# A change to a kernel

A Trainium2 kernel in raw Bass. Each change is traced through the code before it is run; then its result is given, and at the end why.

## The inputs

From the reference program:

~~~python
D_MODEL = 1024
BATCH = 1
SEQ = 256
DEPTH = 4
CHUNK = 64
N_MIXERS = 3
HEAD_DIM = 64
N_HEADS = D_MODEL // HEAD_DIM
D_FF = -(-8 * D_MODEL // (3 * 256)) * 256
RMS_EPS = 1e-6
ROPE_THETA = 10000.0
RW_DECAY_LORA = max(32, int(round(1.8 * D_MODEL ** 0.5 / 32)) * 32)
RW_AAA_LORA = max(32, int(round(1.8 * D_MODEL ** 0.5 / 32)) * 32)
RW_MV_LORA = max(32, int(round(1.3 * D_MODEL ** 0.5 / 32)) * 32)
RW_GATE_LORA = max(32, int(round(0.6 * D_MODEL ** 0.8 / 32)) * 32)
RW_GN_EPS = HEAD_DIM * 1e-5
SB_QBLOCK = 128
DS_TOPK_MAX = 256
DS_IDX_HEADS = 8
DS_IDX_DIM = 64
DS_QBLOCK = CHUNK
DS_IN_WIDTH = 3 * D_MODEL + DS_IDX_HEADS * DS_IDX_DIM + DS_IDX_DIM + DS_IDX_HEADS
N_RWKV = (DEPTH + 2) // 3
N_SB = (DEPTH + 1) // 3
N_DSA = DEPTH // 3
DEPTH_2 = 2
GRID_W = 64
CTX_LEN = 256
EPS = 1e-6
N_MOD = 9
D_FF_2 = 2816
CONV_A_W = 256
CONV_A_K = 3
SGU_W = 256
SGU_GROUPS = 4
SGU_GROUP_W = SGU_W // SGU_GROUPS
CHUNK_2 = 128
DA_HEADS = 4
DA_HEAD_DIM = 64
CONF_W = 256
def setup_inputs(seed=0):
    out = dict(first_inputs(seed))
    for name, value in second_inputs(seed + 1).items():
        if name != "x":
            out[name + "_2"] = value
    return out
def setup_inputs(seed=0):
    import zlib
    import numpy as np
    out = dict(_drawn_inputs(seed))
    spreads = {}
    factors = {'norm_mix': 3.098,
     'norm_ffn': 3.861,
     'rw_w1': 8.0,
     'rw_w2': 8.0,
     'rw_a0': 3.478,
     'rw_v0': 8.0,
     'rw_v1': 3.573,
     'rw_v2': 3.525,
     'rw_k_k': 5.325,
     'rw_k_a': 3.224,
     'rw_ln_w': 7.197,
     'rw_ln_b': 7.513,
     'ds_q_norm': 8.0,
     'ds_k_norm': 8.0,
     'norm_g_2': 4.588,
     'sgu_b_2': 56.1,
     'lam_p_2': 3.077,
     'subln_g_2': 200.0,
     'conf_db_2': 64.0,
     'conf_ln_g_2': 200.0,
     'conf_ln_b_2': 200.0,
     'final_g_2': 23.686}
    for name, (base, spread) in spreads.items():
        noise = np.random.default_rng([zlib.crc32(name.encode()), seed]).standard_normal(out[name].shape)
        drawn = base * np.exp(spread * noise) if base else spread * noise
        out[name] = jnp.asarray(drawn.astype(out[name].dtype))
    for name, factor in factors.items():
        out[name] = (out[name] * factor).astype(out[name].dtype)
    return out
~~~

## The kernel

This version passes the check below. Parts that the changes do not touch are left out, as marked.

~~~python
from contextlib import ExitStack, contextmanager
import numpy as np
import concourse.bass as bass
import concourse.mybir as mybir
F32 = mybir.dt.float32
F32R = mybir.dt.float32r
ACT = mybir.ActivationFunctionType
ALU = mybir.AluOpType
AX_X = mybir.AxisListType.X
P = 128
S = 256
TT = S // P
D = 1024
C = D // P
H = 16
DH = 64
# ... lines 17 to 25 left out
GN_EPS = DH * 1e-5
# ... lines 27 to 30 left out
RING = 4
KPAN = 8
D2 = 2
N_MOD = 9
# ... lines 35 to 57 left out
    def after(self, eng, sem, n=1):
        have = self.at(eng, sem) + n
        self.start(eng, sem, have)
        if (sem, name_of(eng)) in self.turns:
            i, per = self.turns[sem, name_of(eng)]
            assert have > 0
            return i * per + have
        return have if have > 0 else None
# ... lines 66 to 72 left out
        for sem, k in per.items():
# ... lines 74 to 77 left out
    def __init__(self, name, steps, panels, tokens_out=False, direct=False, by_chunk=False):
        self.name, self.steps, self.panels = name, steps, panels
# ... lines 80 to 93 left out
    return Projection(name, C, [(w, 0, 0, 1, 0, operand)], by_chunk=True)
# ... lines 95 to 133 left out
    for lv in range(6):
# ... lines 135 to 139 left out
    at, cols, n = {}, [], 0
    for name, a in parts.items():
        a = np.asarray(a, np.float32)
        at[name] = (n, a.shape[1])
# ... lines 144 to 147 left out
    rows, at, n = [], {}, 0
# ... lines 149 to 151 left out
        at[name] = n
# ... lines 153 to 156 left out
    rows, at, n = [], {}, 0
    for name, k in (("conv_a_w_2", CA_K * D2), ("conf_dw_2", CF_K * D2), ("conf_db_2", D2),
                    ("conf_ln_g_2", D2), ("conf_ln_b_2", D2)):
        at[name] = n
# ... lines 161 to 163 left out
def build(nc, a, out, CONST_AT):
# ... lines 165 to 171 left out
    with ExitStack() as ctx:
        place = [-(-nc.sbuf_base // 64) * 64]
        def sb(name, cols, dt=F32, at=None):
            off = place[0] if at is None else at
            t = nc.alloc_sbuf_tensor_at(name, [P, cols], dt, offset=off)
            if at is None:
                place[0] += -(-cols * 4 // 64) * 64
            return t
        def sem(name):
            return ctx.enter_context(nc.semaphore(name))
        def v3(t, n=S):
            return t[:, :].rearrange("p (c t) -> p c t", t=n)
        SLOT = KPAN * P
        AW = S + 64
        raw = [sb(f"raw{i}", SLOT) for i in range(RING)]
        whi = [sb(f"whi{i}", SLOT, F32R) for i in range(RING)]
        wlo = [sb(f"wlo{i}", SLOT, F32R) for i in range(RING)]
        ada_raw = [sb(f"ada_raw{i}", SLOT, at=place[0] - (2 * RING - i) * SLOT * 4) for i in range(2 * RING)]
        X = sb("X", C * S)
        CTX = sb("CTX", C * S)
        place[0] += 192
        a_at = place[0]
        AH, AL = sb("AH", C * AW, F32R), sb("AL", C * S, F32R)
        VEC = sb("VEC", C * AW, at=a_at)
        place[0] += 64
        cst = sb("cst", sum(n for _, n in CONST_AT.values()))
# ... lines 198 to 204 stand in the diff
        hid = sb("hid", S)
        place[0] += (64 - place[0]) % 256
        w_at = []
        W = []
# ... lines 209 to 213 left out
        OUTH = sb("OUTH", C * S, F32R, at=w_at[7])
        OUTL = sb("OUTL", C * S, F32R, at=w_at[8])
# ... lines 216 to 224 left out
        bank = [ctx.enter_context(nc.psum_tensor(f"bank{i}", [P, 512], F32)) for i in range(8)]
        def const(name):
            o, n = CONST_AT[name]
            return cst[:, o:o + n]
        VEC_v, VEC2_v = v3(VEC, AW)[:, :, AW - NV:AW], v3(VEC2, NV2)
        def vec(name, row, c):
            return VEC_v[:, c, VAT[name] + row:VAT[name] + row + 1]
# ... lines 232 to 234 left out
        after, repeat = counts.after, counts.repeat
        const_landed = sem("const_landed")
        rows_landed = sem("rows_landed")
        x_rows_landed = sem("x_rows_landed")
        rows2_landed = sem("rows2_landed")
        const_rest_landed = sem("const_rest_landed")
# ... lines 241 to 246 stand in the diff
        ada_landed = [sem(f"ada_landed{i}") for i in range((ADA_SETS - 1) * RING)]
        hi_ready = sem("hi_ready")
        lo_ready = sem("lo_ready")
        panels_done = sem("panels_done")
        bank_free = sem("bank_free")
        operand_ready = sem("operand_ready")
# ... lines 253 to 266 left out
        dve_step = sem("dve_step")
        act_step = sem("act_step")
        out_landed = sem("out_landed")
        head_in = sem("head_in")
        head_sums = sem("head_sums")
        head_taken = sem("head_taken")
        root_ready = sem("root_ready")
# ... lines 274 to 277 left out
        lora_taken = sem("lora_taken")
# ... lines 279 to 317 left out
        hi_part = sem("hi_part")
# ... lines 319 to 349 left out
        OUT = (v3(OUTH), v3(OUTL))
        HID = (v3(HH), v3(HL))
        BR = (v3(BRH), v3(BRL))
        G = {}
# ... lines 354 to 364 left out
        for layer in range(DEPTH):
# ... lines 366 to 429 left out
        def load_panel(sp, g, s, slot, k=0):
# ... lines 431 to 462 left out
        def sp_panels(sp, name):
# ... lines 464 to 466 left out
            def step(s, j):
                for k in range(g.pps):
                    slot = (g.p0 + j * g.pps + k) % RING
# ... lines 470 to 478 left out
        def pool_panels(pool, name):
            g = G[name]
            def step(s, j):
                for k, (_, _, _, nk, _, _) in enumerate(g.panels):
                    slot = (g.p0 + j * g.pps + k) % RING
# ... lines 484 to 488 left out
        def act_round(act, g, q):
            slot, n = (g.p0 + q) % RING, g.panels[q % g.pps][3] * g.width
            act.wait_ge(raw_landed[slot], after(act, raw_landed[slot], 16))
            act.activation(whi[slot][:, 0:n], raw[slot][:, 0:n], ACT.Copy).then_inc(hi_ready, 1)
# ... lines 493 to 533 left out
        def act_high_parts(act, name, until):
            f = FFN[name]
            for c in range(high_made[0], until):
# ... lines 537 to 549 left out
                if c == C - 1:
                    act.activation(SQLAST[:, :], xc, ACT.Square).then_inc(last_square, 1)
            high_made[0] = max(high_made[0], until)
        def dve_low_parts(dve, name, until):
            only_squares = FFN[name].gain is None
            for c in range(low_made[0], min(until, C - 1) if only_squares else until):
                dve.wait_ge(hi_part, after(dve, hi_part))
                if not only_squares:
                    dve.tensor_tensor(AL_v[:, c, :], SCALED, AH_v[:, c, 0:S], ALU.subtract).then_inc(operand_ready, 1)
                if c == 0:
                    dve.tensor_copy(SQSUM[:, :], SQUARE).then_inc(scaled_taken, 1)
                elif c < C - 1:
                    done = scaled_taken if c < C - 2 else partial_squares
                    dve.wait_ge(scaled_taken, after(dve, scaled_taken))
                    dve.tensor_tensor(SQSUM[:, :], SQUARE, SQSUM[:, :], ALU.add).then_inc(done, 1)
# ... lines 565 to 589 left out
        def act_squares(act, x, until):
            for c in range(squared[0], until):
                o = slice(c * S, (c + 1) * S)
                act.activation(W[8][:, o], x[:, o], ACT.Square).then_inc(squares_ready, 1)
            squared[0] = max(squared[0], until)
        def pe_panels(pe, name, fills=1, by_hand=False, chunked=False, chunk_ready=operand_ready, after_first=None):
            g = G[name]
            known = [0]
            if not chunked:
                pe.wait_ge(operand_ready, after(pe, operand_ready, fills))
# ... lines 600 to 603 left out
            def tokens_step(s, j):
                for k, (_, _, k0, nk, _, (oh, ol)) in enumerate(g.panels):
                    slot = (g.p0 + j * g.pps + k) % RING
                    pe.wait_ge(lo_ready, after(pe, lo_ready))
                    for tt in range(TT):
                        if k == 0:
                            free_bank()
                        ps = bank[(g.t0 + j * g.tiles + tt) % RING][:, 0:g.width]
                        for c in range(nk):
                            wh, wl = (t[slot][:, c * g.width:(c + 1) * g.width] for t in (whi, wlo))
# ... lines 614 to 617 left out
                    mm.then_inc(panels_done, 1)
            def step(s, j):
# ... lines 620 to 622 left out
                for k, (_, _, k0, nk, tile, (oh, ol)) in enumerate(g.panels):
                    slot = (g.p0 + j * g.pps + k) % RING
                    ps = bank[(g.t0 + j * g.tiles + tile) % RING]
                    if tile not in started:
                        free_bank()
                    pe.wait_ge(lo_ready, after(pe, lo_ready))
                    last_panel = tile not in [x[4] for x in g.panels[k + 1:]]
                    for c in range(nk):
                        if chunked and isinstance(s, int) and s == 0 and k0 + c == known[0]:
                            pe.wait_ge(chunk_ready, after(pe, chunk_ready))
                            known[0] += 1
                        wh, wl = (t[slot][:, c * P:(c + 1) * P] for t in (whi, wlo))
                        for n, (w, o) in enumerate(((wh, oh), (wh, ol), (wl, oh))):
                            mm = pe.matmul(ps[:, 0:o.shape[2]], w, o[:, k0 + c, :], start=tile not in started and c == n == 0,
                                           stop=last_panel and c == nk - 1 and n == 2)
                    started.add(tile)
                    mm.then_inc(panels_done, 1)
                    if after_first and isinstance(s, int) and s == k == 0:
                        after_first()
            if by_hand:
# ... lines 643 to 648 stand in the diff
                dve.wait_ge(panels_done, after(dve, panels_done, g.pps))
                take(s, j, [bank[(g.t0 + j * g.tiles + t) % RING] for t in range(g.tiles)])
            if by_hand:
                return lambda s: step(s, s % g.body)
            steps_of(dve, g, {panels_done: g.body * g.pps, **{k: v * g.body for k, v in (per or {}).items()}}, step)
            dve.wait_ge(bank_free, tiles_of(name))
        def take_copy(dve, dst, scale=None):
            def take(s, j, banks):
                o = dst[:, bass.ds(s * S, S)]
                if scale is None:
                    dve.tensor_copy(o, banks[0][:, 0:S]).then_inc(bank_free, 1)
                else:
                    dve.tensor_scalar(o, banks[0][:, 0:S], scale, None, ALU.mult).then_inc(bank_free, 1)
# ... lines 662 to 667 left out
        def take_residual(dve, x, gate=None):
            def take(s, j, banks):
                o = x[:, bass.ds(s * S, S)]
                if gate is None:
                    dve.tensor_tensor(o, o, banks[0][:, 0:S], ALU.add).then_inc(bank_free, 1)
                else:
                    dve.scalar_tensor_tensor(o, banks[0][:, 0:S], gate[:, bass.ds(s, 1)], o,
                                                          ALU.mult, ALU.add).then_inc(bank_free, 1)
            return take
        def split(dve, src, dst=None):
            hi, lo = dst or A
            n = src.shape[1] // S
            src = src[:, :].rearrange("p (c t) -> p c t", t=S)
            dve.tensor_copy(hi[:, 0:n], src).then_inc(dve_step, 1)
            dve.wait_ge(dve_step, after(dve, dve_step))
            dve.tensor_tensor(lo[:, 0:n], src, hi[:, 0:n], ALU.subtract).then_inc(operand_ready, 1)
            dve.wait_ge(operand_ready, after(dve, operand_ready))
        def act_norm(act, x, h=None, shift=None):
# ... lines 686 to 688 left out
            act.activation(STD[:, :], bank[4][:, 0:S], ACT.Sqrt, bias=eps[:, 0:1], scale=1.0 / D).then_inc(std_ready, 1)
            if h is None:
                return
            for c in range(C):
                o, i = AH_v[:, c, 0:S], h[:, c * S:(c + 1) * S]
                act.wait_ge(h_ready, after(act, h_ready))
                if shift:
                    act.activation(o, i, ACT.Identity, bias=shift(c)).then_inc(hi_part, 1)
                else:
                    act.activation(o, i, ACT.Copy).then_inc(hi_part, 1)
# ... lines 699 to 703 left out
        def dve_norm(dve, x, gain, h, shift=None, to_operand=True):
# ... lines 705 to 707 left out
            def rest(c):
                o = slice(c * S, (c + 1) * S)
                dve.wait_ge(h_ready, after(dve, h_ready))
                dve.wait_ge(hi_part, after(dve, hi_part))
# ... lines 712 to 715 left out
                op.then_inc(operand_ready, 1)
# ... lines 717 to 723 left out
            if to_operand:
                rest(C - 2)
                rest(C - 1)
                dve.wait_ge(operand_ready, after(dve, operand_ready, C))
# ... lines 728 to 738 left out
        def act_ffn(act, name):
# ... lines 740 to 742 left out
            def gate(s, j, k):
                if k == 0 and isinstance(s, int) and s == 0:
                    act.wait_ge(sums_ready, after(act, sums_ready))
                    act.activation(STD[:, :], bank[4][:, 0:S], ACT.Sqrt, bias=eps[:, 0:1], scale=1.0 / D).then_inc(std_ready, 1)
# ... lines 747 to 763 left out
        def pe_ffn_down(pe, name, by_hand=False):
            return pe_panels(pe, f"{name}.down", chunked=True, chunk_ready=hidden_ready, by_hand=by_hand)
        def dve_ffn(dve, name):
# ... lines 767 to 769 left out
            dve.wait_ge(operand_ready, after(dve, operand_ready, C))
# ... lines 771 to 775 left out
            def step(s, j):
                banks = [bank[(g.t0 + j * g.tiles + t) % RING] for t in range(g.tiles)]
                b = j % 2
                dve.wait_ge(panels_done, after(dve, panels_done))
# ... lines 780 to 782 left out
                dve.wait_ge(panels_done, after(dve, panels_done))
# ... lines 784 to 797 left out
                dve.tensor_tensor(HL[:, o], hidden, HH[:, o], ALU.subtract).then_inc(hidden_ready, 1)
# ... lines 799 to 802 left out
        def pe_heads(pe, mat, src, chunks=C, first=4):
            pe.wait_ge(head_in, after(pe, head_in))
            for c in range(chunks):
                mm = pe.matmul(bank[first + c // 2][:, (c % 2) * S:(c % 2 + 1) * S], mat, src[:, c * S:(c + 1) * S],
                               start=True, stop=True)
                if c % 2 or c == chunks - 1:
                    mm.then_inc(head_sums, 1)
        def dve_heads(dve, take, chunks=C, first=4):
            for c in range(0, chunks, 2):
                dve.wait_ge(head_sums, after(dve, head_sums))
                n = min(2, chunks - c) * S
                op = take(slice(c * S, c * S + n), bank[first + c // 2][:, 0:n])
            return op
        def act_inverse_root(act, t):
            act.activation(t, t, ACT.Ln).then_inc(act_step, 1)
            act.wait_ge(act_step, after(act, act_step))
            act.activation(t, t, ACT.Exp, scale=-0.5).then_inc(root_ready, 1)
        offset = sb("offset", 4)
        RW_H, RW_D, RW_XA, RW_XB, RW_R, RW_K, RW_A, RW_CUM, RW_G = W[0], W[1], W[2], CTX, W[3], W[4], W[6], W[7], W[8]
        RW_Q, RW_P, RW_B, RW_C, RW_Y, RW_BONUS = W[3], W[0], W[1], W[4], W[6], W[2]
# ... lines 823 to 829 left out
        KK_MIN = 1e-24
        HALF = [slice(h * Q4 // 2, (h + 1) * Q4 // 2) for h in range(2)]
        INV_BANKS = [(bank[0], bank[1], bank[2]), (bank[3], bank[4], bank[6])]
        OUT_BANKS, STATE_BANKS = (bank[5], bank[4]), (bank[2], bank[6])
# ... lines 834 to 839 stand in the diff
        def rw_values(layer):
            return VF if layer == 0 else W[5]
        def lora_parts(layer):
            parts = [("w", RW_XB, lw1, L_W), ("a", RW_XB, la1, L_A)]
# ... lines 844 to 858 left out
        def pe_lora(pe, part, first=False):
            name, x, w1, n = part
            pe.wait_ge(lora_in, after(pe, lora_in))
            if not first:
                pe.wait_ge(lora_taken, after(pe, lora_taken, 4))
# ... lines 864 to 875 left out
            for t in range(C):
                if t >= 4:
                    pe.wait_ge(lora_taken, after(pe, lora_taken))
# ... lines 879 to 889 left out
        def act_lora(act, part, j):
# ... lines 891 to 903 left out
            for t in range(C):
# ... lines 905 to 911 left out
                op.then_inc(lora_taken, 1)
# ... lines 913 to 918 left out
        def act_entry(act, layer):
            if layer:
# ... lines 921 to 923 left out
                act.activation(STD[:, :], bank[4][:, 0:S], ACT.Sqrt, bias=eps[:, 0:1], scale=1.0 / D).then_inc(std_ready, 1)
            tile = act_panels(act, f"rw{layer}.r", by_hand=True)
            def high(c):
                act.wait_ge(mixed_ready, after(act, mixed_ready))
                act.activation(AH_v[:, c, 0:S], rw_mixed(c), ACT.Copy).then_inc(hi_part, 1)
# ... lines 929 to 940 left out
        def pe_entry(pe, layer):
# ... lines 942 to 944 left out
            oh, ol = g.panels[0][5]
            assert g.t0 % RING == 0
            pe.wait_ge(x_ready if layer == 0 else bank_free, 4 if layer == 0 else g.t0)
            counts.start(pe, bank_free, g.t0 + g.n_tiles - RING)
            for k in range(C):
                slot = (g.p0 + k) % RING
                pe.wait_ge(lo_ready, after(pe, lo_ready))
                pe.wait_ge(operand_ready, after(pe, operand_ready))
                for t in range(C):
                    ps = bank[t // 2][:, (t % 2) * S:(t % 2 + 1) * S]
                    wh, wl = (w[slot][:, t * P:(t + 1) * P] for w in (whi, wlo))
# ... lines 956 to 958 left out
                mm.then_inc(panels_done, 1)
        def dve_entry(dve, layer):
# ... lines 961 to 970 left out
            for i in range(C + 2):
# ... lines 972 to 976 left out
                if 1 <= i <= C:
# ... lines 978 to 980 left out
                    dve.tensor_tensor(RW_D[:, o + 1:o + S], rw_h(c)[:, 0:S - 1], RW_H[:, o + 1:o + S],
                                      ALU.subtract).then_inc(dve_step, 1)
                    dve.wait_ge(dve_step, after(dve, dve_step))
                    if c >= 2:
                        dve.wait_ge(operand_ready, after(dve, operand_ready))
                    dve.scalar_tensor_tensor(rw_mixed(c), RW_D[:, o:o + S], vec("rw_mix", 2 * layer, c), rw_h(c),
                                             ALU.mult, ALU.add).then_inc(mixed_ready, 1)
                if i >= 2:
                    c = i - 2
                    dve.wait_ge(hi_part, after(dve, hi_part))
                    dve.tensor_tensor(AL_v[:, c, :], rw_mixed(c), AH_v[:, c, 0:S], ALU.subtract).then_inc(operand_ready, 1)
            dve.wait_ge(mixed_ready, after(dve, mixed_ready, 2))
            dve.wait_ge(operand_ready, after(dve, operand_ready, 2))
        def dve_take_r(dve, layer):
            dve.wait_ge(panels_done, after(dve, panels_done, C))
            for b in range(RING):
                dve.tensor_copy(RW_R[:, b * 2 * S:(b + 1) * 2 * S], bank[b][:, :]).then_inc(bank_free, 2)
            dve.wait_ge(bank_free, tiles_of(f"rw{layer}.r"))
        def act_rwkv(act, layer):
# ... lines 1000 to 1005 left out
            act_panels(act, f"rw{layer}.k")
            act_lora(act, parts[1], j)
            act_panels(act, f"rw{layer}.v")
            for part in parts[2:]:
                act_lora(act, part, j)
            act.wait_ge(head_taken, after(act, head_taken))
            act_inverse_root(act, RW_BONUS[:, :])
            act.wait_ge(decay_ready, after(act, decay_ready))
            act.activation(RW_CUM[:, :], RW_XB[:, :], ACT.Exp, scale=-DECAY).then_inc(exp_ready, 1)
            act.activation(RW_XB[:, :], RW_XB[:, :], ACT.Exp, scale=DECAY).then_inc(exp_ready, 1)
            act_ada_rows(act, bank[0], ADA_FIRST)
            act_ada_place(act, layer // 3, bank[0], 0, ADA_FIRST)
            for ch in range(NCH):
                for k, t in enumerate((VT, BT, CT)):
                    act.wait_ge(turned_ready, after(act, turned_ready))
                    act.activation(t, bank[5 + k % 2][:, :], ACT.Copy).then_inc(turned_taken, 1)
                act.wait_ge(rhs_ready, after(act, rhs_ready))
                act.activation(RHS, bank[3][:, :], ACT.Copy).then_inc(rhs_taken, 1)
                for lv in range(1, 6):
# ... lines 1025 to 1041 stand in the diff
                group, quarter = ada_panel_of(rnd, j)
                row = group if group < ADA_FIRST else (group - ADA_FIRST) % RING
                data, landed = ada_slot(rnd, j)
                if half == 0:
                    pe.wait_ge(landed, after(pe, landed, 16))
                c = quarter * (ADA_ROWS // P) + half
                mm = pe.matmul(ps[32 * row:32 * row + 32, :], cond[:, 32 * c:32 * c + 32], data[:, half * ADA_N:(half + 1) * ADA_N],
# ... lines 1049 to 1051 left out
        def pe_ada_turn(pe, ps, groups):
            n = 32 * groups
            pe.wait_ge(ada_rows, after(pe, ada_rows))
            for k in range(ADA_N // P):
                mm = pe.transpose(ps[:, k * P:k * P + n], ada_tok[0:n, k * P:(k + 1) * P], const("ident")[0:n, 0:n])
            mm.then_inc(ada_turned, 1)
        def act_ada_rows(act, ps, groups):
            act.wait_ge(direct_used, after(act, direct_used, RING * groups))
            act.activation(ada_tok[0:32 * groups, :], ps[0:32 * groups, :], ACT.Copy).then_inc(ada_rows, 1)
        def act_ada_place(act, l, ps, first, groups):
# ... lines 1062 to 1067 left out
        def pe_ada_start(pe, layer):
            for slot in range(RING):
                counts.start(pe, raw_landed[slot], 16 * G[f"ada{layer // 3}"].p0 // RING)
            pe.wait_ge(bank_free, tiles_of(f"rw{layer}.v"))
# ... lines 1072 to 1075 left out
        def pe_scan(pe, layer):
# ... lines 1077 to 1081 left out
            def fill():
                ch, v = visits[0] // VISITS, visits[0] % VISITS
# ... lines 1084 to 1093 left out
            for ch in range(NCH):
# ... lines 1095 to 1141 left out
                for h in range(2):
# ... lines 1143 to 1150 left out
                    if ch < NCH - 1:
# ... lines 1152 to 1158 left out
        def pe_rwkv(pe, layer):
# ... lines 1160 to 1165 left out
            pe_panels(pe, f"rw{layer}.k")
            pe_lora(pe, parts[1])
            pe_panels(pe, f"rw{layer}.v")
            for part in parts[2:]:
                pe_lora(pe, part)
            pe.wait_ge(lora_taken, after(pe, lora_taken, 4))
            if layer == 0:
                pe.wait_ge(const_rest_landed, after(pe, const_rest_landed, 16))
            pe_heads(pe, const("headones"), RW_D)
# ... lines 1175 to 1183 stand in the diff
                                         const(mask).unsqueeze(1).to_broadcast([P, dst.shape[1] // DH, DH]), ALU.mult)
            def eye_minus(t):
                v = t.rearrange("p (c t) -> p c t", t=DH)
                return dve.scalar_tensor_tensor(v, v, -1.0, const("eye64").unsqueeze(1).to_broadcast([P, C, DH]),
                                                ALU.mult, ALU.add)
            wend = WEND[:, :].rearrange("p (c n) -> p c n", n=NCH)
            for ch in range(NCH):
                for k, (dst, mask) in enumerate(((N_, "before"), (L_, "below"), (GCP, "before"), (GBQ, "upto"), (GCQ, "upto"))):
# ... lines 1192 to 1203 left out
                for lv in range(1, 6):
                    for h, banks in zip(HALF, INV_BANKS):
                        dve.wait_ge(inv_off, after(dve, inv_off))
                        last = dve.tensor_tensor(IY[:, h], IY[:, h], banks[1][:, h], ALU.subtract)
                        if lv < 5:
                            dve.tensor_tensor(IX[:, h], IX[:, h], banks[2][:, h], ALU.subtract)
# ... lines 1210 to 1221 stand in the diff
                        dve.tensor_tensor(STATE[:, h], STATE[:, h], src, ALU.add).then_inc(dve_step, 1)
                        dve.wait_ge(dve_step, after(dve, dve_step))
                        src = STATE[:, h]
# ... lines 1225 to 1232 stand in the diff
            dve_entry(dve, layer)
            def mixed(k, dst):
                for c in range(C):
                    cs = slice(c * S, (c + 1) * S)
                    op = dve.scalar_tensor_tensor(dst[:, cs], RW_D[:, cs], vec("rw_mix", 6 * j + k, c), RW_H[:, cs],
                                                  ALU.mult, ALU.add)
# ... lines 1239 to 1246 left out
            split(dve, RW_XA)
# ... lines 1248 to 1263 left out
            dve.wait_ge(lora_taken, after(dve, lora_taken, 16))
            if layer:
                dve.wait_ge(lora_mid, after(dve, lora_mid))
                dve.wait_ge(lora_taken, after(dve, lora_taken, 8))
                dve.tensor_tensor(RW_D[:, :], VF[:, :], V[:, :], ALU.subtract).then_inc(dve_step, 1)
                dve.wait_ge(dve_step, after(dve, dve_step))
                dve.tensor_tensor(RW_D[:, :], RW_D[:, :], RW_XA[:, :], ALU.mult).then_inc(dve_step, 1)
# ... lines 1271 to 1275 left out
            dve.tensor_tensor(b[:, :], kk[:, :], kk[:, :], ALU.mult).then_inc(head_in, 1)
            dve.wait_ge(head_in, after(dve, head_in))
            t = RW_BONUS
            dve.scalar_tensor_tensor(v3(t), v3(RW_A), -1.0, vec_b("rw_k_a", j), ALU.add, ALU.mult).then_inc(dve_step, 1)
            dve.wait_ge(dve_step, after(dve, dve_step))
            dve.scalar_tensor_tensor(RW_K[:, :], t[:, :], 1.0, RW_K[:, :], ALU.add, ALU.mult).then_inc(dve_step, 1)
            dve.wait_ge(dve_step, after(dve, dve_step))
            dve_heads(dve, lambda s, ps: dve.tensor_scalar(t[:, s], ps, KK_MIN, None, ALU.max)).then_inc(head_taken, 1)
            dve.wait_ge(head_taken, after(dve, head_taken))
# ... lines 1285 to 1287 left out
            for c in range(C):
                cs = slice(c * S, (c + 1) * S)
                op = dve.tensor_tensor_scan(RW_XB[:, cs], const("carry"), RW_CUM[:, cs], 0.0, ALU.mult, ALU.add)
# ... lines 1291 to 1294 left out
            dve.tensor_tensor(v3(b), v3(b), vec_b("rw_r_k", j), ALU.mult).then_inc(head_in, 1)
            dve.wait_ge(head_in, after(dve, head_in))
            dve.wait_ge(root_ready, after(dve, root_ready))
            dve.tensor_tensor(kk[:, :], kk[:, :], t[:, :], ALU.mult).then_inc(dve_step, 1)
            dve.wait_ge(dve_step, after(dve, dve_step))
            dve_heads(dve, lambda s, ps: dve.tensor_tensor(t[:, s], ps, V[:, s], ALU.mult))
# ... lines 1301 to 1305 left out
            dve.tensor_copy(WEND[:, :].unsqueeze(2), g64[1][:, :, CHUNK - 1:CHUNK])
            dve.tensor_tensor(RW_Q[:, :], RW_R[:, :], RW_CUM[:, :], ALU.mult)
            dve.wait_ge(exp_ready, after(dve, exp_ready))
            dve.tensor_tensor(RW_C[:, :], RW_K[:, :], RW_XB[:, :], ALU.mult)
# ... lines 1310 to 1338 stand in the diff
        def slots(t, n=4):
            return [t[:, k * HS:(k + 1) * HS] for k in range(n)]
        SB_AT = [sum(S - j * P for j in range(st)) for st in range(TT + 1)]
        SB_N = SB_AT[TT]
# ... lines 1343 to 1347 left out
        SB_BANK = (4, 5, 2, 3)
        def head_rows(hd):
            return slice(DH * (hd % 2), DH * (hd % 2) + DH), hd // 2
        def pe_sb(pe):
            pe_norm(pe)
            for n in "qkv":
                pe_panels(pe, f"sb.{n}", fills=0, chunked=n == "q")
# ... lines 1355 to 1385 left out
            pairs = [(hd, hd + 1) for hd in range(0, H, 2)]
# ... lines 1387 to 1404 left out
        def act_sb(act):
# ... lines 1406 to 1408 left out
            pairs = [(hd, hd + 1) for hd in range(0, H, 2)]
            def softplus(pair_):
                for hd in pair_:
                    act.wait_ge(z_ready, after(act, z_ready))
                    act.activation(SB_SP[hd % 4], bank[SB_BANK[hd % 4]][:, 0:SB_N], ACT.Abs).then_inc(act_step, 1)
                for hd in pair_:
                    act.wait_ge(act_step, after(act, act_step))
                    act.activation(SB_SP[hd % 4], SB_SP[hd % 4], ACT.Exp, scale=-1.0).then_inc(act_step, 1)
                for hd in pair_:
                    act.wait_ge(act_step, after(act, act_step))
                    act.activation(SB_SP[hd % 4], SB_SP[hd % 4], ACT.Ln, bias=1.0).then_inc(exps_ready, 1)
            softplus(pairs[0])
            for g, pair_ in enumerate(pairs):
                if g + 1 < len(pairs):
                    softplus(pairs[g + 1])
                for hd in pair_:
                    act.wait_ge(logit_ready, after(act, logit_ready))
                    act.activation(SB_LOG[hd % 8], SB_LOG[hd % 8], ACT.Exp).then_inc(att_raw, 1)
# ... lines 1427 to 1429 left out
        def dve_sb(dve, layer):
# ... lines 1431 to 1434 left out
            def masked(hd):
                b = hd % 4
                dve.wait_ge(exps_ready, after(dve, exps_ready))
                ps = bank[SB_BANK[b]][:, 0:SB_N]
                dve.scalar_tensor_tensor(SB_SP[b], ps, 0.0, SB_SP[b], ALU.max, ALU.add).then_inc(dve_step, 1)
                dve.wait_ge(dve_step, after(dve, dve_step))
                dve.tensor_tensor(SB_MASKED[b], SB_SP[b], const("earlier"), ALU.mult).then_inc(later_in, 1)
# ... lines 1442 to 1451 left out
                dve.tensor_tensor(o, o, const("earlier"), ALU.mult).then_inc(att_ready, 1)
# ... lines 1453 to 1456 left out
            pairs = [(hd, hd + 1) for hd in range(0, H, 2)]
# ... lines 1458 to 1769 left out
        def sp_setup(sp):
            sp.dma_start(cst[:, 0:IDENT], a["const"][:, 0:IDENT]).then_inc(const_landed, 16)
# ... lines 1772 to 1784 left out
        def sp_const_rest(sp):
            sp.dma_start(cst[:, IDENT:], a["const"][:, IDENT:]).then_inc(const_rest_landed, 16)
# ... lines 1787 to 1794 left out
        def pe_setup(pe):
# ... lines 1796 to 1799 left out
            for c in range(C):
                mm = pe.transpose(bank[6][:, c * NV:(c + 1) * NV], ROWS[0:NV, c * P:(c + 1) * P], const("ident")[0:NV, 0:NV])
# ... lines 1802 to 1806 left out
        def pe_small_tables(pe):
            pe.wait_ge(rows2_landed, after(pe, rows2_landed, 16 * N_TABLES))
            for c in range(2):
                pe.transpose(bank[5][:, c * NV2:(c + 1) * NV2], ROWS2[0:NV2, c * P:(c + 1) * P], const("ident")[0:NV2, 0:NV2])
            pe.transpose(bank[5][:, 2 * NV2:2 * NV2 + 12], ROWS3[0:12, :], const("ident")[0:12, 0:12]).then_inc(vec_turned, 1)
            pe.wait_ge(vec_ready, after(pe, vec_ready, 2))
        def dve_turn_in(dve, dst, quarters=((0, 0), (1, 1), (2, 2), (3, 3))):
            for k, b in quarters:
                dve.wait_ge(x_turned, after(dve, x_turned))
                dve.tensor_copy(dst[:, k * 2 * S:(k + 1) * 2 * S], bank[b][:, :]).then_inc(x_ready, 1)
                dve.wait_ge(x_ready, after(dve, x_ready))
# ... lines 1818 to 1823 stand in the diff
            dve_turn_in(dve, X, ((0, 0), (1, 1)))
            dve.wait_ge(const_landed, after(dve, const_landed, 16))
            dve.wait_ge(std_ready, after(dve, std_ready))
            dve.reciprocal(X_INV, X_SUMS).then_inc(dve_step, 1)
            dve.wait_ge(dve_step, after(dve, dve_step))
            for tt in range(TT):
                op = dve.tensor_scalar(STD[:, tt * P:(tt + 1) * P], const("ident"), X_INV[:, tt:tt + 1], None, ALU.mult)
# ... lines 1831 to 1840 left out
        def act_setup(act):
            act.wait_ge(x_rows_landed, after(act, x_rows_landed, 16))
            for tt in range(TT):
                op = act.activation(W[3][:, tt * D:(tt + 1) * D], XROWS[:, tt * D:(tt + 1) * D], ACT.Square,
                                    accum_out=X_SUMS[:, tt:tt + 1])
            op.then_inc(act_step, 1)
            act.wait_ge(act_step, after(act, act_step))
            act.wait_ge(consts_set, after(act, consts_set))
            act.activation(X_SUMS, X_SUMS, ACT.Sqrt, bias=eps[:, 0:1], scale=1.0 / D).then_inc(std_ready, 1)
# ... lines 1850 to 1879 left out
        def act_lambda(act):
            act.wait_ge(lam_sums, after(act, lam_sums))
            act.activation(LAM[:, 0:2], bank[6][:, 0:2], ACT.Exp).then_inc(lam_exp, 1)
        def pe_lambda(pe):
            pe.wait_ge(lam_in, after(pe, lam_in))
            pe.matmul(bank[6][:, 0:2], const("headones"), LAM[:, 2:4], start=True, stop=True).then_inc(lam_sums, 1)
# ... lines 1886 to 1889 left out
        def dve_lambda_out(dve, l):
            dve.wait_ge(lam_exp, after(dve, lam_exp))
            dve.tensor_tensor(LAM[:, 4:5], LAM[:, 1:2], LAM[:, 0:1], ALU.subtract).then_inc(dve_step, 1)
            dve.wait_ge(dve_step, after(dve, dve_step))
            dve.tensor_scalar(LAM[:, 5:6], LAM[:, 4:5], -lam_init[l], None, ALU.add).then_inc(dve_step, 1)
            dve.wait_ge(dve_step, after(dve, dve_step))
        def dve_modulation(dve, l):
# ... lines 1897 to 1899 left out
            bias = VEC_v[:, :, row:row + N_MOD].rearrange("p c n -> p n c")
            for k, s in enumerate("xc"):
                m = MOD[l, s]
                dve.tensor_tensor(m.rearrange("p (n c) -> p n c", c=C), b4[:, :, :, k], bias, ALU.add).then_inc(dve_step, 1)
                dve.wait_ge(dve_step, after(dve, dve_step))
                for n in range(3):
                    g = VAT["norm_g_2"] + 3 * l + n
                    dve.scalar_tensor_tensor(
                        GAIN[l, s][:, n * C:(n + 1) * C], m[:, (3 * n + 1) * C:(3 * n + 2) * C], 1.0,
                        VEC_v[:, :, g], ALU.add, ALU.mult).then_inc(dve_step, 1)
# ... lines 1910 to 1922 left out
        for layer in range(DEPTH):
# ... lines 1924 to 1971 left out
        DP = [[W[6][:, (2 * b + m) * HS:(2 * b + m + 1) * HS] for m in range(2)] for b in range(2)]
# ... lines 1973 to 2052 left out
        def act_diff(act, s):
            nk = S * len(keys_of(s))
            def powers(u):
                b = u % 2
                act.wait_ge(da_max, after(act, da_max))
                for m in range(2):
                    op = act.activation(DP[b][m][:, 0:nk], bank[4 + m][:, 0:nk], ACT.Exp, scale=DA_D ** -0.5,
                                        bias=da_top[:, 4 * b + m:4 * b + m + 1],
# ... lines 2061 to 2068 left out
        def dve_diff(dve, s):
# ... lines 2070 to 2080 left out
            def mix(u):
# ... lines 2082 to 2087 left out
                p0, p1 = (x[:, 0:nk] for x in DP[b])
# ... lines 2089 to 2533 left out
    table, at = constants()
# ... lines 2535 to 2542 left out
~~~

## The check

Each version is built for the chip and then run in the instruction-level simulator with its race detector on. The run must end, and the outputs must be finite and agree with the reference within bounds. A version can fail by a data race, a semaphore race, a deadlock, NaN or inf, wrong values, a read of memory that it has not written, or a refusal by the build. The simulator fills memory that was never written with NaN and refuses most reads of bytes that still belong to an earlier tile.

## Change 1, to the kernel above

~~~diff
--- before.py
+++ after.py
@@ -198,7 +198,7 @@
         VEC2 = sb("VEC2", 2 * NV2)
         VEC3 = sb("VEC3", 12)
         ones = sb("ones", P)
-        eps = sb("eps", 2)
+        eps = sb("eps", 3)
         STD = sb("STD", S)
         RSTD = sb("RSTD", S)
         silu = [sb(f"silu{i}", S) for i in range(2)]
@@ -241,6 +241,14 @@
         diag_ready = sem("diag_ready")
         rstd_ready = sem("rstd_ready")
         h_copied = sem("h_copied")
+        centre_made = sem("centre_made")
+        centred = sem("centred")
+        centred_taken = sem("centred_taken")
+        centre_squares = sem("centre_squares")
+        spread_ready = sem("spread_ready")
+        bonus_gated = sem("bonus_gated")
+        gate_scaled = sem("gate_scaled")
+        y_gated = sem("y_gated")
         mixed_ready = sem("mixed_ready")
         lora_landed = sem("lora_landed")
         raw_landed = [sem(f"raw_landed{i}") for i in range(RING)]
@@ -643,6 +651,21 @@
                 return lambda s: step(s, s % g.body)
             n = g.body * g.pps
             steps_of(pe, g, {bank_free: RING, lo_ready: n}, step, peel=chunked)
+        def pe_first_tiles(pe, name, n):
+            g = G[name]
+            oh, ol = g.panels[0][5]
+            pe.wait_ge(bank_free, after(pe, bank_free, n))
+            pe.wait_ge(lo_ready, after(pe, lo_ready, n))
+            for c in range(C):
+                pe.wait_ge(operand_ready, after(pe, operand_ready))
+                for s in range(n):
+                    slot = (g.p0 + s) % RING
+                    ps = bank[(g.t0 + s) % RING][:, 0:S]
+                    wh, wl = (w[slot][:, c * P:(c + 1) * P] for w in (whi, wlo))
+                    for k, (w, o) in enumerate(((wh, oh), (wh, ol), (wl, oh))):
+                        mm = pe.matmul(ps, w, o[:, c, :], start=c == k == 0, stop=c == C - 1 and k == 2)
+                    if c == C - 1:
+                        mm.then_inc(panels_done, 1)
         def dve_tiles(dve, name, take, per=None, by_hand=False):
             g = G[name]
             def step(s, j):
@@ -834,6 +857,9 @@
         ADA_BANK = bank[7]
         VISITS = 1 + 5 * 4 + 4
         ADA_VISITS = (0, 3, 6, 9, 12, 15, 18, 20)
+        CENTRE = sb("CENTRE", P, at=a_at)
+        CENTRED, SPREAD = bank[0:4], bank[4:8]
+        FIRST_TILES = 3
         cond = sb("cond", C * 32)
         ada_tok = sb("ada_tok", ADA_N, at=l_at + 7 * Q4 * 4)
         both = [sb(f"both{l}", N_MOD * C * 2) for l in range(D2)]
@@ -1025,17 +1051,43 @@
                     for h, banks in zip(HALF, INV_BANKS):
                         act.wait_ge(inv_half, after(act, inv_half))
                         act.activation(IT[:, h], banks[0][:, h], ACT.Copy).then_inc(inv_half_taken, 1)
+                    if ch == 1 and lv < 5:
+                        if lv == 1:
+                            act.wait_ge(bonus_gated, after(act, bonus_gated))
+                        for c in (2 * lv - 2, 2 * lv - 1):
+                            cs = slice(c * S, (c + 1) * S)
+                            op = act.activation(RW_G[:, cs], RW_G[:, cs], ACT.Copy, scale=vec("rw_ln_w", layer // 3, c))
+                        if lv == 4:
+                            op.then_inc(gate_scaled, 1)
                 act_ada_rows(act, ADA_BANK, 4)
                 for h, banks in zip(HALF, INV_BANKS):
                     act.wait_ge(sol_ready, after(act, sol_ready))
                     act.activation(SOL[:, h], banks[0][:, h], ACT.Copy, scale=-1.0).then_inc(sol_taken, 1)
                 act_ada_place(act, layer // 3, ADA_BANK, ADA_FIRST + 4 * ch, 4)
             out_panels = G[f"rw{layer}.out"]
+            pairs = [slice(2 * p * S, 2 * (p + 1) * S) for p in range(4)]
+            def squared_pair(p):
+                act.wait_ge(centred, after(act, centred))
+                act.activation(RW_B[:, pairs[p]], CENTRED[p][:, :], ACT.Square).then_inc(centre_squares, 1)
             for slot in range(RING):
                 counts.start(act, raw_landed[slot], 16 * out_panels.p0 // RING)
-                act_round(act, out_panels, slot)
-            act.wait_ge(head_taken, after(act, head_taken))
-            act_inverse_root(act, RW_Y[:, :])
+            act_round(act, out_panels, 0)
+            squared_pair(0)
+            squared_pair(1)
+            act_round(act, out_panels, 1)
+            squared_pair(2)
+            squared_pair(3)
+            act_round(act, out_panels, 2)
+            for p in range(4):
+                act.wait_ge(spread_ready, after(act, spread_ready))
+                act.activation(SPREAD[p][:, :], SPREAD[p][:, :], ACT.Ln, bias=eps[:, 2:3], scale=1.0 / DH).then_inc(act_step, 1)
+            act_round(act, out_panels, 3)
+            for p in range(4):
+                act.wait_ge(act_step, after(act, act_step))
+                act.activation(SPREAD[p][:, :], SPREAD[p][:, :], ACT.Exp, scale=-0.5).then_inc(root_ready, 1)
+            for p in range(4):
+                act.wait_ge(y_gated, after(act, y_gated))
+                act.activation(OUTH[:, pairs[p]], SPREAD[p][:, :], ACT.Copy).then_inc(hi_part, 1)
             act_panels(act, f"rw{layer}.out")
         def pe_ada_half(pe, rnd, half, ps):
             for j in range(RING):
@@ -1175,9 +1227,25 @@
             pe_heads(pe, const("headones"), RW_D)
             pe_ada_start(pe, layer)
             pe_scan(pe, layer)
-            pe_heads(pe, const("headones"), RW_Y)
-            pe_heads(pe, const("headones"), RW_D)
-            pe_panels(pe, f"rw{layer}.out")
+            pe.wait_ge(centre_made, after(pe, centre_made))
+            for p in range(4):
+                if p % 2 == 0:
+                    pe.wait_ge(head_in, after(pe, head_in))
+                for c in range(2):
+                    cs = slice((2 * p + c) * S, (2 * p + c + 1) * S)
+                    mm = pe.matmul(CENTRED[p][:, c * S:(c + 1) * S], CENTRE[:, :], RW_Y[:, cs], start=True, stop=True)
+                mm.then_inc(centred, 1)
+            for p in range(4):
+                pe.wait_ge(centre_squares, after(pe, centre_squares))
+                for c in range(2):
+                    cs = slice((2 * p + c) * S, (2 * p + c + 1) * S)
+                    mm = pe.matmul(SPREAD[p][:, c * S:(c + 1) * S], const("headones"), RW_B[:, cs], start=True, stop=True)
+                mm.then_inc(spread_ready, 1)
+            pe.wait_ge(centred_taken, after(pe, centred_taken, 4))
+            pe_first_tiles(pe, f"rw{layer}.out", FIRST_TILES)
+            tile = pe_panels(pe, f"rw{layer}.out", by_hand=True, chunked=True)
+            for s in range(FIRST_TILES, C):
+                tile(s)
         def dve_scan(dve, layer):
             def masked(dst, src, mask):
                 return dve.tensor_tensor(dst.rearrange("p (c t) -> p c t", t=DH), src.rearrange("p (c t) -> p c t", t=DH),
@@ -1210,12 +1278,26 @@
                             last = masked(LOFF[:, h], L_[:, h], f"lower{lv + 1}")
                         last.then_inc(inv_taken, 1)
                         dve.wait_ge(inv_taken, after(dve, inv_taken))
+                    if ch == 0 and lv < 5:
+                        if lv == 1:
+                            dve.wait_ge(lora_taken, after(dve, lora_taken, 8))
+                        for c in (2 * lv - 2, 2 * lv - 1):
+                            cs = slice(c * S, (c + 1) * S)
+                            op = dve.scalar_tensor_tensor(RW_BONUS[:, cs], RW_BONUS[:, cs], vec("rw_ln_b", layer // 3, c),
+                                                          RW_G[:, cs], ALU.add, ALU.mult)
+                        if lv == 4:
+                            op.then_inc(bonus_gated, 1)
+                            dve.wait_ge(bonus_gated, after(dve, bonus_gated))
+                    elif ch == 0:
+                        dve.scalar_tensor_tensor(CENTRE[:, :], const("headones"), -1.0 / DH, const("ident"),
+                                                 ALU.mult, ALU.add).then_inc(centre_made, 1)
                 for k, h in enumerate(HALF):
                     dve.wait_ge(chunk_out, after(dve, chunk_out))
                     cs = slice(k * C // 2, (k + 1) * C // 2)
                     y = dve.tensor_copy(v3(RW_Y)[:, cs, ch * CHUNK:(ch + 1) * CHUNK],
                                         OUT_BANKS[k][:, h].rearrange("p (c t) -> p c t", t=CHUNK))
                     if ch == NCH - 1:
+                        y.then_inc(head_in, 1)
                         continue
                     src = STATE_BANKS[k][:, h]
                     if ch:
@@ -1225,8 +1307,7 @@
                     dve.tensor_tensor(STATE[:, h].rearrange("p (c t) -> p c t", t=DH), src.rearrange("p (c t) -> p c t", t=DH),
                                       wend[:, cs, ch:ch + 1].to_broadcast([P, C // 2, DH]), ALU.mult).then_inc(state_ready, 1)
                     dve.wait_ge(state_ready, after(dve, state_ready))
-            y.then_inc(head_in, 1)
-            dve.wait_ge(head_in, after(dve, head_in))
+            dve.wait_ge(head_in, after(dve, head_in, 2))
         def dve_rwkv(dve, layer):
             j = layer // 3
             V = rw_values(layer)
@@ -1310,29 +1391,25 @@
             dve.tensor_tensor(b[:, :], b[:, :], RW_XB[:, :], ALU.mult).then_inc(scan_in, 1)
             dve.wait_ge(scan_in, after(dve, scan_in))
             dve_scan(dve, layer)
-            y, yc = RW_Y, RW_P
-            dve_heads(dve, lambda s, ps: dve.scalar_tensor_tensor(
-                yc[:, s], ps, -1.0 / DH, y[:, s], ALU.mult, ALU.add)).then_inc(dve_step, 1)
-            dve.wait_ge(dve_step, after(dve, dve_step))
-            dve.tensor_tensor(b[:, :], yc[:, :], yc[:, :], ALU.mult).then_inc(head_in, 1)
-            dve.wait_ge(head_in, after(dve, head_in))
-            dve_heads(dve, lambda s, ps: dve.tensor_scalar(y[:, s], ps, 1.0 / DH, GN_EPS, ALU.mult, ALU.add)).then_inc(head_taken, 1)
-            dve.wait_ge(head_taken, after(dve, head_taken))
-            dve.wait_ge(root_ready, after(dve, root_ready))
-            dve.tensor_tensor(yc[:, :], yc[:, :], y[:, :], ALU.mult).then_inc(dve_step, 1)
-            dve.wait_ge(dve_step, after(dve, dve_step))
-            dve.wait_ge(lora_taken, after(dve, lora_taken, 8))
-            for c in range(C):
-                cs = slice(c * S, (c + 1) * S)
-                op = dve.scalar_tensor_tensor(yc[:, cs], yc[:, cs], vec("rw_ln_w", j, c), RW_BONUS[:, cs], ALU.mult, ALU.add)
-            op.then_inc(dve_step, 1)
-            dve.wait_ge(dve_step, after(dve, dve_step))
-            for c in range(C):
-                cs = slice(c * S, (c + 1) * S)
-                op = dve.scalar_tensor_tensor(yc[:, cs], yc[:, cs], vec("rw_ln_b", j, c), RW_G[:, cs], ALU.add, ALU.mult)
-            op.then_inc(dve_step, 1)
-            dve.wait_ge(dve_step, after(dve, dve_step))
-            split(dve, yc, OUT)
+            yc = RW_P
+            pairs = [slice(2 * p * S, 2 * (p + 1) * S) for p in range(4)]
+            dve.wait_ge(gate_scaled, after(dve, gate_scaled))
+            for p in range(4):
+                dve.wait_ge(centre_squares, after(dve, centre_squares))
+                dve.tensor_tensor(yc[:, pairs[p]], CENTRED[p][:, :], RW_G[:, pairs[p]], ALU.mult).then_inc(centred_taken, 1)
+            dve.wait_ge(centred_taken, after(dve, centred_taken, 4))
+            def low(p):
+                dve.wait_ge(hi_part, after(dve, hi_part))
+                dve.tensor_tensor(OUTL[:, pairs[p]], SPREAD[p][:, :], OUTH[:, pairs[p]], ALU.subtract).then_inc(operand_ready, 2)
+            for p in range(4):
+                dve.wait_ge(root_ready, after(dve, root_ready))
+                dve.tensor_tensor(SPREAD[p][:, :], SPREAD[p][:, :], yc[:, pairs[p]], ALU.mult).then_inc(dve_step, 1)
+                dve.wait_ge(dve_step, after(dve, dve_step))
+                dve.tensor_tensor(SPREAD[p][:, :], SPREAD[p][:, :], RW_BONUS[:, pairs[p]], ALU.add).then_inc(y_gated, 1)
+                if p:
+                    low(p - 1)
+            low(3)
+            dve.wait_ge(operand_ready, after(dve, operand_ready, 8))
             dve_residual(dve, f"rw{layer}.out", X)
         Q_, K_, VT_, O_ = W[3], W[4], W[5], W[6]
         HS = TT * S
@@ -1818,6 +1895,7 @@
         X_SUMS, X_INV = offset[:, 0:TT], offset[:, TT:2 * TT]
         def dve_setup(dve):
             dve.memset(eps[:, 0:1], EPS)
+            dve.memset(eps[:, 2:3], GN_EPS)
             dve.memset(cond[:, :], 0.0)
             dve.memset(ones[:, :], 1.0).then_inc(consts_set, 1)
             dve.wait_ge(consts_set, after(dve, consts_set))
~~~

### Trace

1. The hunks, in order.
- `eps` grows to 3 columns; eight new semaphores.
- New `pe_first_tiles`: banks `(g.t0 + s) % RING`, waits on `bank_free`, `lo_ready`, `operand_ready`, increments `panels_done`.
- `CENTRE` is an fp32 tensor at `a_at`; `CENTRED` is banks 0-3, `SPREAD` banks 4-7.
- `act_rwkv`: scales `RW_G` (W[8]) in chunk 1; the tail squares `CENTRED` into `RW_B` (W[1]), runs Ln and Exp in `SPREAD`, and copies to `OUTH`.
- `pe_rwkv`: centring matmuls, spread matmuls, then the out tiles by hand.
- `dve_scan`: gates `RW_BONUS` and builds `CENTRE` in chunk 0; `head_in` now rises twice.
- `dve_rwkv`: new tail writing `yc` (W[0]), `SPREAD`, `OUTL`.
- `dve_setup`: `eps[:, 2:3]` is set to `GN_EPS`.

2. Space and `eps`. 12 bytes round to 64, as 8 did, so no address moves. The memset precedes the `ones` memset that carries `consts_set`, and `act_setup` waits on that semaphore long before the Ln reads column 2.

3. Does `CENTRE` overwrite live bytes? It covers 512 bytes at `a_at`, which is `AH` columns 0-127. `VEC_v` uses columns `AW - NV:AW` of each 320-wide chunk. The passing code writes `AH_v[:, c, 0:S]`, so the vectors lie at column 256 or above and are clear of `CENTRE`. The last printed TensorE reads of `AH` are in `rw.v`, which VectorE drains through `panels_done` before the scan. TensorE reads `CENTRE` after `centre_made`. Its read is known to ScalarE through `centred` before later `AH` writes. `CENTRE` is fp32 like `const("headones")`. Whether any scan buffer aliases `a_at` is in lines left out.

4. Arithmetic. The old result was (yc·rstd·w + bonus + b)·G. The new one is bonus' = (bonus + b)·G, G' = G·w, yc' = centred·G', result = rstd·yc' + bonus', which is equal. `ident − headones/64` is symmetric, so the matmul yields y minus the head mean. Ln(sum/64 + `GN_EPS`) followed by Exp(−0.5·) gives rstd. `lv` 1..4 yields c = 0,1 up to 6,7, all eight chunks.

5. `RW_G` ordering. VectorE waits `lora_taken` +8, the wait moved out of the tail. It then reads G in chunk 0 and increments `bonus_gated` on the last op. ScalarE waits for that before overwriting G in chunk 1. VectorE waits `gate_scaled` before reading G'. Could the early wait deadlock? ScalarE finishes every `act_lora` before its scan loop, so the increments already exist. `RW_BONUS` was written by `dve_heads` before the `scan_in` self-wait. ScalarE's earlier root work on W[2] is closed by `root_ready`.

6. `head_in`. In the last chunk k=0 copies columns of chunks 0-3 and k=1 those of chunks 4-7, one increment each. TensorE waits +1 at p=0 (chunks 0,1; p=1 reads 2,3) and +1 at p=2 (chunks 4-7). VectorE waits +2. Before the change each engine counted two increments in this tail, the scan's and the squares'; both now count two.

7. Banks 0-3 at the centring matmuls. Who last used them? ScalarE's `SOL` copies of banks 0 and 3 end in `sol_taken`. The `head_in` increment follows `chunk_out`, and TensorE's wait on `sol_taken` lies in the left-out scan lines. Banks 1 and 2 were read by VectorE before the `head_in` op, under the `inv_taken` and `state_ready` self-waits. At p=0,1 VectorE may still copy k=1 from bank 4, a different bank. ScalarE reads `CENTRED[p]` after `centred`. VectorE reads it only after `centre_squares`, so the two readers of one bank never overlap, as the Trainium skill, PSUM — Partial Sum Buffer, requires even of two reads.

8. Banks 4-7 at the spread matmuls. These follow centring p=2 on TensorE, which waited for both `head_in` increments, so the copies from banks 5 and 4 are finished. Bank 7 is `ADA_BANK`. ScalarE's last `act_ada_place` precedes `squared_pair(3)` on its queue, and spread p=3 waits for that square's `centre_squares`; the body of `act_ada_place` is left out. The chain on `SPREAD[p]` runs `spread_ready`, Ln, `act_step`, Exp, `root_ready`, mult, `dve_step`, add, `y_gated`, Copy, `hi_part`, subtract. Each link has its wait.

9. Does the `act_step` count line up? Four Ln ops raise it to n+4, and Exp p waits n+p+1. `act_round` increments `hi_ready` only. On VectorE `root_ready` and `hi_part` each get four increments and four waits. `low(p-1)` waits on a Copy that needs only `y_gated` p, already issued, so no cycle forms.

10. Aliases of the outputs. `OUTL` sits at `w_at[8]`, the bytes of `RW_G`. VectorE reads G' in four ops and then waits `centred_taken` +4 before any `low`. ScalarE's G writes are closed by `gate_scaled`. `OUTH` sits at `w_at[7]` (`RW_CUM`), and ScalarE writes it after `y_gated`. W[1] and W[0] were read by TensorE in the scan; the squares wait `centred` and `yc` waits `centre_squares`, both downstream of later matmuls. The Trainium skill, TensorE: Matmul & The Clock Gate, states that matmuls finish in program order, which closes those reads.

11. `pe_first_tiles` with n=3. The ring banks are 0-3, formerly `CENTRED`, and `centred_taken` +4 comes first. `bank_free` +3 replaces three `free_bank()` calls. `lo_ready` +3 needs rounds 0-2, issued before the Ln loop. `operand_ready` is waited +1 per c while each `low` adds 2. With base b, c=0 waits b+1 and c=1 waits b+2, both met only by `low(0)`; c=6,7 are met by `low(3)` at b+8. Can b+1 be met by different increments? A single producer jumps b to b+2, so only one increment meets it. `bank_free` already rises by 2 in `dve_take_r`. Whether the detector objects to a wait at b+1, a value the semaphore never holds, the Trainium skill does not say. The three groups use three different banks, each with `start` on its first matmul. `panels_done` rises once per tile at c=7.

12. Tiles 3-7. `chunked=True` skips the `operand_ready` wait, and the `s == 0` chunk waits never fire for s ≥ 3; all eight chunks are known from step 11. The totals are 8 `lo_ready`, 8 `panels_done` and 8 `bank_free`. Tile 3 takes the fourth ring bank, and tile 4 waits for tile 0's residual. `act_panels` follows four hand rounds as before; its body is left out. The slot is `g.p0 + s` against `g.p0 + j * g.pps`, equal for s<3 with one panel per step.

13. Weighing. No printed line gives a certain fault; counts, aliases and banks all close. The riskiest new access is `OUTL` overwriting `RW_G`, closed by `dve.wait_ge(centred_taken, after(dve, centred_taken, 4))`. The remaining doubts are the odd-valued `operand_ready` waits and the reuse of banks 0, 3 and 7, whose closing lines are partly left out. The forecast is a pass.

Verdict before the run: it passes the check (chance of passing: 62 in 100).

### Result

The version passed the check. It also gave the right result on a Trainium2 chip.

## Why change 1 passed

A near version failed with a data race:

~~~text
PsumBankConflict: PSUM bank conflict (core 0): Activation READ(bank0) and the earlier DVE READ(bank0) both use PSUM bank 0, partitions 0-31, and nothing orders them: the earlier instruction is DVE instruction #323 and engine Activation is only synchronized with DVE instructions through #321.
Prior Instruction I-33802 : DVE TensorTensor wait:S[centred]>=1 out=[dt.float32@W0_84_set:[[2048, 128], [1, 512]]] in=[dt.float32@bank0_set:[[512, 128], [1, 512]], dt.float32@W8_92_set:[[2048, 128], [1, 512]]] op=AluOpType.mult  update:S[centred_taken]++1
[cut]
~~~

From that version to this one:

~~~diff
--- before.py
+++ after.py
@@ -1396,5 +1396,5 @@
             dve.wait_ge(gate_scaled, after(dve, gate_scaled))
             for p in range(4):
-                dve.wait_ge(centred, after(dve, centred))
+                dve.wait_ge(centre_squares, after(dve, centre_squares))
                 dve.tensor_tensor(yc[:, pairs[p]], CENTRED[p][:, :], RW_G[:, pairs[p]], ALU.mult).then_inc(centred_taken, 1)
             dve.wait_ge(centred_taken, after(dve, centred_taken, 4))
~~~

The tail puts each centred pair in one PSUM bank, `CENTRED[p]` = banks 0-3, and two engines read it: ScalarE in `squared_pair` (the Square into `RW_B`) and VectorE in the product with `RW_G` into `yc`. The deciding rule is in the Trainium skill, PSUM — Partial Sum Buffer: two engines may not touch one bank and quadrant at once, even when both only read; the chip raises a collision error and readers can get wrong data. The message states the same rule.

The near version had `dve.wait_ge(centred, after(dve, centred))`. Both readers then waited only on TensorE's matmul, and nothing ordered them against each other. The message names that pair for p=0: the VectorE multiply with `wait:S[centred]>=1`, reading bank0 and W8 and writing W0, against an Activation read of bank0, likely the Square of `squared_pair(0)`, whose instruction text is cut.

The passing version waits with `dve.wait_ge(centre_squares, after(dve, centre_squares))`. The Square itself increments that semaphore and had waited on `centred`, so for each p the order is matmul, ScalarE read, VectorE read. TensorE's reuse of banks 0-3 follows `pe.wait_ge(centred_taken, after(pe, centred_taken, 4))`, which now covers both readers. The near version on a chip: not run.

The trace in hindsight. Step 7 decided it: VectorE reads `CENTRED[p]` only after `centre_squares`, the line the near version lacked. Step 13 named `OUTL` over `RW_G` as riskiest instead.

Step 9 is loose in "needs only `y_gated` p": the Copy of pair p-1 needs the p-th increment and, by ScalarE's queue, the four Exp ops before it; still no cycle.

The pass settles, for the checker, the odd-valued `operand_ready` waits and the reuse of banks 0, 3 and 7. Steps 3, 7, 8 and 12 rested partly on left-out lines.

To carry over. When a change gives one PSUM bank and quadrant two readers on different engines, check that one reader waits for the other's completion; both waiting only on the producing matmul leaves the two reads unordered.
